# A change to a kernel

A Trainium2 kernel in Tile. Each change is traced through the code before it is run; then its result is given, and at the end why.

## The inputs

From the reference program:

~~~python
D_MODEL = 1024
BATCH = 1
SEQ = 512
DEPTH = 1
F_WIDTH = D_MODEL
F_GROUPS = 4
F_GROUP_DIM = F_WIDTH // F_GROUPS
M_WIDTH = 2 * D_MODEL
M_HEADS = 4
M_HEAD_DIM = M_WIDTH // M_HEADS
QKV_BLOCK = 4
CONV_K = 5
CHUNK = 128
N_BRANCHES = 2
EPS = 1e-6
IN_COLS = 2 * F_WIDTH + 3 * M_WIDTH + N_BRANCHES * D_MODEL
kernel_name = "hybrid_fnet_mlstm_gated_block"
_drawn_inputs = setup_inputs
def setup_inputs(seed: int = 0) -> dict:
    key = jax.random.key(seed)
    ks = jax.random.split(key, 24)
    def nrm(k, shape, scale):
        return jax.random.normal(k, shape, jnp.float32) * scale
    gate_in = 3 * M_WIDTH
    f_bias = jnp.broadcast_to(jnp.linspace(3.0, 6.0, M_HEADS, dtype=jnp.float32), (DEPTH, M_HEADS))
    nb = M_WIDTH // QKV_BLOCK
    return {
        "x": nrm(ks[0], (BATCH, SEQ, D_MODEL), 1.0),
        "norm_w": 1.0 + nrm(ks[1], (DEPTH, D_MODEL), 0.02),
        "w_in": nrm(ks[2], (DEPTH, D_MODEL, IN_COLS), D_MODEL ** -0.5),
        "w_fourier": nrm(ks[3], (DEPTH, F_WIDTH, D_MODEL), F_WIDTH ** -0.5),
        "conv_w": nrm(ks[4], (DEPTH, CONV_K, M_WIDTH), CONV_K ** -0.5),
        "conv_b": nrm(ks[5], (DEPTH, M_WIDTH), 0.02),
        "w_q": nrm(ks[6], (DEPTH, nb, QKV_BLOCK, QKV_BLOCK), QKV_BLOCK ** -0.5),
        "w_k": nrm(ks[7], (DEPTH, nb, QKV_BLOCK, QKV_BLOCK), QKV_BLOCK ** -0.5),
        "w_v": nrm(ks[8], (DEPTH, nb, QKV_BLOCK, QKV_BLOCK), QKV_BLOCK ** -0.5),
        "w_igate_fwd": nrm(ks[9], (DEPTH, gate_in, M_HEADS), 0.1 * gate_in ** -0.5),
        "b_igate_fwd": nrm(ks[10], (DEPTH, M_HEADS), 0.1),
        "w_fgate_fwd": nrm(ks[11], (DEPTH, gate_in, M_HEADS), 0.1 * gate_in ** -0.5),
        "b_fgate_fwd": f_bias + nrm(ks[12], (DEPTH, M_HEADS), 0.01),
        "w_igate_bwd": nrm(ks[13], (DEPTH, gate_in, M_HEADS), 0.1 * gate_in ** -0.5),
        "b_igate_bwd": nrm(ks[14], (DEPTH, M_HEADS), 0.1),
        "w_fgate_bwd": nrm(ks[15], (DEPTH, gate_in, M_HEADS), 0.1 * gate_in ** -0.5),
        "b_fgate_bwd": f_bias + nrm(ks[16], (DEPTH, M_HEADS), 0.01),
        "hnorm_w": 1.0 + nrm(ks[17], (DEPTH, M_WIDTH), 0.02),
        "skip_w": 1.0 + nrm(ks[18], (DEPTH, M_WIDTH), 0.02),
        "w_mlstm": nrm(ks[19], (DEPTH, M_WIDTH, D_MODEL), M_WIDTH ** -0.5),
        "w_out": nrm(ks[20], (DEPTH, D_MODEL, D_MODEL), D_MODEL ** -0.5),
        "final_norm_w": 1.0 + nrm(ks[21], (D_MODEL,), 0.02),
    }
def setup_inputs(seed=0):
    import zlib
    import numpy as np
    out = dict(_drawn_inputs(seed))
    spreads = {}
    factors = {'norm_w': 3.095,
     'conv_b': 3.349,
     'w_igate_fwd': 3.915,
     'b_igate_fwd': 64.0,
     'w_fgate_fwd': 8.0,
     'w_igate_bwd': 3.878,
     'b_igate_bwd': 26.019,
     'w_fgate_bwd': 8.0,
     'hnorm_w': 53.285,
     'skip_w': 25.273,
     'final_norm_w': 7.58}
    for name, (base, spread) in spreads.items():
        noise = np.random.default_rng([zlib.crc32(name.encode()), seed]).standard_normal(out[name].shape)
        drawn = base * np.exp(spread * noise) if base else spread * noise
        out[name] = __import__('jax').numpy.asarray(drawn.astype(out[name].dtype))
    for name, factor in factors.items():
        out[name] = (out[name] * factor).astype(out[name].dtype)
    return out
~~~

## The kernel

This version passes the check below. Parts that the changes do not touch are left out, as marked.

~~~python
from contextlib import ExitStack
import concourse.bass as bass
import concourse.tile as tile
from concourse import mybir
from concourse._compat import with_exitstack
F32 = mybir.dt.float32
F32R = mybir.dt.float32r
AF = mybir.ActivationFunctionType
ALU = mybir.AluOpType
AX = mybir.AxisListType
S = 512
D = 1024
P = 128
NH = 4
EPS = 1e-6
NRAW = 3
NWARM = 10
FROM_PSUM = 8
Z_FIRST = 2
Z_EARLY = 3
Z_FILL = 1
O_POOL = (0, 1, 2, 3)
Z_POOL = (0, 1)
CONV0 = 3
CLAG = 5
GP0 = 3
FOLD_AT = 3
XML0 = 2
GLAG = 4
def XML_ENG(gp, ve, i):
    return gp if i >= XML0 else ve
UNORM = 4
V_NW, V_CB, V_CW, V_HN, V_SK = 0, 8, 24, 104, 120
V_WQ, V_WV, V_WK, V_WKR, V_END = 136, 200, 264, 328, 584
C_ID, C_MASK, C_BSEL, C_SEL, C_END = 0, 128, 160, 168, 296
F_CC, F_ST, F_ROW, F_END = 0, 514, 1026, 1155
@with_exitstack
def hybrid_block(ctx: ExitStack, tc, xT, xn, units, vecs, gates, gbias, consts, dft, fnw, out):
    nc = tc.nc
    te, ve, se, gp = nc.tensor, nc.vector, nc.scalar, nc.gpsimd
    top = ctx.enter_context(tc.tile_pool(name="top", bufs=1))
    ps = ctx.enter_context(tc.tile_pool(name="ps", bufs=4, space=bass.MemoryType.PSUM))
    count = [0]
    def tl(tag, shape, dtype=F32, bufs=1):
        count[0] += 1
        return top.tile(shape, dtype, tag=tag, name=f"{tag}_{count[0]}", bufs=bufs)
    def bank(tag, cols=512, rows=P):
        count[0] += 1
        return ps.tile([rows, cols], F32, tag=tag, name=f"{tag}_{count[0]}", bufs=4)
    def t2k(dtype=F32, cols=S):
        return tl("t2k", [P, cols], dtype, bufs=3)
    def hi_of(dst, src, scale=1.0):
        se.activation(dst, src, AF.Copy, scale=scale)
    def lo_of(eng, dst, src, hi):
        eng.tensor_tensor(out=dst, in0=src, in1=hi.bitcast(F32), op=ALU.subtract)
    def mm3(acc, wh, wl, xh, xl, start, stop):
        te.matmul(acc, wh, xh, start=start, stop=False)
        te.matmul(acc, wh, xl, start=False, stop=False)
        te.matmul(acc, wl, xh, start=False, stop=stop)
    nunits = units.shape[0]
    raws, split = {}, {}
    state = {"raw": 0, "split": 0, "next": 0}
    def fetch():
        i = state["raw"]
        if i < nunits:
            raws[i] = tl("raw", [P, 1024], bufs=NRAW)
            nc.sync.dma_start(raws[i], units[i])
            state["raw"] += 1
    def raw_unit(i):
        while state["raw"] <= i:
            fetch()
        return raws.pop(i)
    def prepare(eng=None):
        i = state["split"]
        if i < nunits - 8:
            r = raw_unit(i)
            hi = tl("whi", [P, 1024], F32R, bufs=2)
            lo = tl("wlo", [P, 1024], F32R, bufs=2)
            hi_of(hi, r)
            lo_of(eng or ve, lo, r, hi)
            split[i] = (hi, lo)
            state["split"] += 1
            fetch()
    def unit(eng=None, ahead=1):
        i = state["next"]
        while state["split"] < min(i + 1 + ahead, nunits - 8):
            prepare(eng)
        state["next"] += 1
        return split.pop(i)
    ones = tl("ones", [P, P])
# ... lines 91 to 96 left out
    for n in range(NWARM):
        te.matmul(junk[:, 0:P], ones, ones, start=True, stop=True)
    vc = tl("vecs", [P, V_WKR])
    def col(o):
        return vc[:, o : o + 1]
    xt2 = [tl(t, [P, 2, S]) for t in ("so0", "so1", "sz0", "sz1")]
    xt = [xt2[k // 2][:, k % 2, :] for k in range(8)]
    nc.sync.dma_start(vc[:, 0:8], vecs[:, 0:8])
    nc.sync.dma_start(xt[0], xT[0])
    raws[0] = tl("raw", [P, 1024], bufs=NRAW)
    state["raw"] = state["split"] = 1
    split[0] = (tl("whi", [P, 1024], F32R, bufs=2), tl("wlo", [P, 1024], F32R, bufs=2))
    for n in range(2):
        hs = slice(n * S, (n + 1) * S)
        nc.sync.dma_start(raws[0][:, hs], units[0][:, hs])
        hi_of(split[0][0][:, hs], raws[0][:, hs])
        lo_of(ve, split[0][1][:, hs], raws[0][:, hs], split[0][0][:, hs])
    for k in range(1, 8):
        nc.sync.dma_start(xt[k], xT[k])
    fetch()
    nc.sync.dma_start(vc[:, 8:V_WKR], vecs[:, 8:V_WKR])
    wkr = tl("a_col", [P, 16, 4, 4])
    nc.sync.dma_start(wkr, vecs[:, V_WKR:V_END].rearrange("p (i c d) -> p i c d", i=16, c=4))
    ident_c = tl("consts", [P, C_END])
    nc.sync.dma_start(ident_c, consts)
    ident = ident_c[:, C_ID : C_ID + P]
    mask = ident_c[:, C_MASK : C_MASK + 32]
    grep = {}
    for n, t in enumerate(("sa5", "sb5", "sa6", "sb6", "sa7", "sb7")):
        j, half = n // 2, n % 2
        grep[j, half] = tl(t, [P, 8, 16, 4])
        nc.sync.dma_start(grep[j, half], gates[:, j, 8 * half : 8 * half + 8].rearrange("p i (g d) -> p i g d", d=4))
    fetch()
    h_hi = [tl(f"hhi{k}", [P, 2, S], F32R) for k in range(4)]
    h_lo = [tl(f"hlo{k}", [P, 2, S], F32R) for k in range(4)]
    def hv(t, k):
        return t[k // 2][:, k % 2, :]
    def wview(name):
        return vc[:, name : name + 64].rearrange("p (i d) -> p i d", i=16)
    xw_hi = [tl(f"sa{8 + k}", [P, S], F32R) for k in range(8)]
    xw_lo = [tl(f"sb{8 + k}", [P, S], F32R) for k in range(8)]
    for k in range(8):
        hi_of(xw_hi[k], xt[k], scale=col(V_NW + k))
        ve.scalar_tensor_tensor(out=xw_lo[k], in0=xt[k], scalar=col(V_NW + k), in1=xw_hi[k].bitcast(F32),
                                op0=ALU.mult, op1=ALU.subtract)
    sqs = []
    for g in range(2):
        part = []
        for k in range(4):
            sq = tl(f"{('sa', 'sb')[g]}{k}", [P, S])
            if g == 0:
                gp.tensor_tensor(out=sq, in0=xt[k], in1=xt[k], op=ALU.mult)
            else:
                se.activation(sq, xt[4 + k], AF.Square)
            part.append(sq)
        for k in range(1, 4):
            (gp, ve)[g].tensor_tensor(out=part[0], in0=part[0], in1=part[k], op=ALU.add)
        sqs.append(part[0])
    w_gate = [tl(f"wf{j}", [P, 16, 32], F32R) for j in range(2)]
    m4 = tl("m4", [P, 16, 4])
    prod = tl("em_r", [P, 16, 4, 4])
    ve.tensor_tensor(out=prod, in0=wkr, in1=wview(V_WQ).unsqueeze(2).to_broadcast([P, 16, 4, 4]), op=ALU.mult)
    ve.tensor_reduce(out=m4, in_=prod, axis=AX.X, op=ALU.add)
    ve.tensor_scalar(out=m4, in0=m4, scalar1=float(512.0 ** -0.5), scalar2=None, op0=ALU.mult)
    def fold_gates():
        folds = [tl("sa4", [P, 2, 16, 16]), tl("sb4", [P, 1, 16, 16])]
        for j, off in enumerate((V_WQ, V_WK, V_WV)):
            dst = folds[j // 2][:, j % 2]
            for half in range(2):
                hs = slice(8 * half, 8 * half + 8)
                g = grep[j, half]
                gp.tensor_tensor(out=g, in0=g, in1=wview(off)[:, hs].unsqueeze(2).to_broadcast([P, 8, 16, 4]), op=ALU.mult)
                ve.tensor_reduce(out=dst[:, hs, :], in_=g, axis=AX.X, op=ALU.add)
        f = folds[0]
        ve.tensor_tensor(out=f[:, 0], in0=f[:, 0], in1=f[:, 1], op=ALU.add)
        for j in range(2):
            src = folds[j][:, 0]
            se.activation(w_gate[j][:, :, 0:16], src, AF.Copy)
            ve.tensor_tensor(out=w_gate[j][:, :, 16:32], in0=src, in1=w_gate[j][:, :, 0:16].bitcast(F32), op=ALU.subtract)
    gate_ps = bank("wk", rows=32)
    pending = []
    xm, xc = {}, {}
    def gate_mm(item, last):
        i, ops = item
        n = 0
        for j, (h, l) in enumerate(ops):
            for r in (h, l):
                te.matmul(gate_ps, w_gate[j][:, i, :], r, start=i == 0 and n == 0, stop=last and n == 3)
                n += 1
    rb = tl("vblk", [P, S])
    def norm_rows():
        ssq = bank("wk", cols=4)
        for b in range(4):
            for g in range(2):
                te.matmul(ssq[:, b : b + 1], sqs[g][:, b * P : (b + 1) * P], ones[:, 0:1], start=g == 0, stop=g == 1)
        rc = tl("rc", [P, 4])
        ve.tensor_scalar(out=rc, in0=ssq, scalar1=1.0 / D, scalar2=EPS, op0=ALU.mult, op1=ALU.add)
        gp.tensor_tensor(out=rc, in0=rc, in1=mhalf[:, 0:1].to_broadcast([P, 4]), op=ALU.pow)
        diag = tl("sa1", [P, 4, P])
        ve.tensor_tensor(out=diag, in0=ident.unsqueeze(1).to_broadcast([P, 4, P]),
                         in1=rc.unsqueeze(2).to_broadcast([P, 4, P]), op=ALU.mult)
        rbp = bank("wk")
        te.matmul(rbp, ones, diag.rearrange("p b c -> p (b c)"), start=True, stop=True)
        se.activation(rb, rbp, AF.Copy)
    def norm_h(ks):
        for k in ks:
            t = xt[k]
            gp.tensor_tensor(out=t, in0=t, in1=rb, op=ALU.mult)
            hi_of(hv(h_hi, k), t, scale=col(V_NW + k))
            ve.scalar_tensor_tensor(out=hv(h_lo, k), in0=t, scalar=col(V_NW + k), in1=hv(h_hi, k).bitcast(F32),
                                    op0=ALU.mult, op1=ALU.subtract)
    slots = ["phi", "plo", "vhi", "vlo"]
    def conv(i, src):
        cv = t2k()
        cw = [col(V_CW + 5 * i + k) for k in range(5)]
        se.activation(cv, src, AF.Identity, scale=cw[2], bias=col(V_CB + i))
        for k, o, s in ((0, slice(2, 512), slice(0, 510)), (1, slice(1, 512), slice(0, 511)),
                        (3, slice(0, 511), slice(1, 512)), (4, slice(0, 510), slice(2, 512))):
            ve.scalar_tensor_tensor(out=cv[:, o], in0=src[:, s], scalar=cw[k], in1=cv[:, o], op0=ALU.mult, op1=ALU.add)
        if i % 6 < 4:
            xmh, xml, xch, xcl = (tl(f"{slots[i % 6]}{n}", [P, S], F32R) for n in range(4))
        else:
            pr = [tl(f"{('so', 'sz')[i % 6 - 4]}{n}", [P, 2, S], F32R) for n in range(2)]
            xmh, xml, xch, xcl = pr[0][:, 0, :], pr[0][:, 1, :], pr[1][:, 0, :], pr[1][:, 1, :]
        hi_of(xmh, src)
        lo_of(XML_ENG(gp, ve, i), xml, xm[i], xmh)
        xc[i] = tl(f"sb{i}", [P, S])
        se.activation(xc[i], cv, AF.Silu)
        hi_of(xch, xc[i])
        lo_of(ve, xcl, xc[i], xch)
        pending.append((i, ((xch, xcl), (xmh, xml))))
    def proj(eng=None):
        wh, wl = unit(eng)
        acc = bank("acc")
        for k in range(8):
            ks = slice(k * P, (k + 1) * P)
            mm3(acc, wh[:, ks], wl[:, ks], hv(h_hi, k), hv(h_lo, k), k == 0, k == 7)
        return acc
    sz = []
    def z_unit(d):
        if not sz:
            z2 = [tl(f"sz{n}", [P, 2, S]) for n in range(2)]
            sz.extend(z2[n // 2][:, n % 2, :] for n in range(4))
        acc = proj(gp if d in Z_POOL else ve)
        se.activation(sz[d], acc, AF.Silu)
    late = []
    for i in range(16):
        wh, wl = unit(eng=gp if i >= GP0 else ve)
        acc = bank("acc")
        for k in range(8):
            ks = slice(k * P, (k + 1) * P)
            xh, xl = (xw_hi[k], xw_lo[k]) if i < UNORM else (hv(h_hi, k), hv(h_lo, k))
            mm3(acc, wh[:, ks], wl[:, ks], xh, xl, k == 0, k == 7)
        if i == 0:
            norm_rows()
        xm[i] = tl(f"sa{i}", [P, S])
        if i < UNORM:
            ve.tensor_tensor(out=xm[i], in0=acc, in1=rb, op=ALU.mult)
        else:
            se.activation(xm[i], acc, AF.Copy)
        if i in (1, 2):
            norm_h(range(4 * i - 4, 4 * i))
        if i == FOLD_AT:
            fold_gates()
        late.append((i, xm[i] if i < FROM_PSUM else acc))
        if i >= CONV0 and late:
            conv(*late.pop(0))
        while len(late) > CLAG:
            conv(*late.pop(0))
        if i >= FROM_PSUM - 1:
            while late:
                conv(*late.pop(0))
        while len(pending) > (GLAG if i < FROM_PSUM else 2):
            gate_mm(pending.pop(0), False)
    for d in range(Z_FIRST):
        z_unit(d)
    while pending:
        item = pending.pop(0)
        gate_mm(item, not pending)
    a_col = tl("a_col", [P, 4, 64])
    em_r = tl("em_r", [P, S], F32R)
    mx_r = tl("mx_r", [P, S], F32R)
    bsel = tl("bsel", [P, 8], F32R)
# ... lines 280 to 294 left out
        se.activation(e, e, AF.Exp, scale=-1.0)
        ve.tensor_scalar(out=u, in0=e, scalar1=1.0, scalar2=None, op0=ALU.add)
        ve.scalar_tensor_tensor(out=w, in0=u, scalar=-1.0, in1=e, op0=ALU.add, op1=ALU.subtract)
        se.activation(u, u, AF.Ln)
        ve.scalar_tensor_tensor(out=w, in0=z, scalar=0.0, in1=w, op0=ALU.min, op1=ALU.add)
        ve.tensor_tensor(out=w, in0=w, in1=u, op=ALU.subtract)
        fc = e
        ve.tensor_tensor_scan(out=fc, data0=ones[0:64, 0:1].to_broadcast([64, S]), data1=w, initial=0.0,
                              op0=ALU.mult, op1=ALU.add)
        a, mx = u, z
        ve.tensor_tensor(out=a, in0=ig, in1=fc, op=ALU.subtract)
        ve.tensor_tensor_scan(out=mx, data0=a, data1=a, initial=0.0, op0=ALU.max, op1=ALU.max)
        ve.tensor_tensor(out=fc, in0=fc, in1=mx, op=ALU.add)
        an, mxn, mn = s5, s0, s4
        for dst, srct in ((an, a), (mxn, mx), (mn, fc)):
            ve.tensor_copy(dst[0:32, :], srct[0:32, :])
            ve.tensor_copy(dst[32:64, ::-1], srct[32:64, :])
        for dst, srct in ((mx_r, mxn), (em_r, mn)):
# ... lines 313 to 316 left out
    def gate_cols(an):
        tp = bank("acc", cols=256)
        for b in range(4):
            te.transpose(tp[:, b * 64 : (b + 1) * 64], an[:, b * P : (b + 1) * P], ident[0:64, 0:64])
        ve.tensor_copy(a_col.rearrange("p b r -> p (b r)"), tp)
    ones_r = tl("ones_r", [P, 1], F32R)
    se.activation(ones_r, ones[:, 0:1], AF.Copy)
    u_hi, u_lo = {}, {}
    rows = gate_chain()
    for h in range(NH):
        c0 = 4 * h
        mb = tl("t2k", [P, 4, 32, 4], bufs=3)
        vb = tl("vblk", [P, 4, 32, 4])
        mh = tl("mhi", [P, 4, P], F32R)
        ml = tl("mlo", [P, 4, P], F32R)
        mk = mask.unsqueeze(1).unsqueeze(3).to_broadcast([P, 4, 32, 4])
        gp.tensor_tensor(out=mb, in0=m4[:, c0 : c0 + 4, :].unsqueeze(2).to_broadcast([P, 4, 32, 4]), in1=mk, op=ALU.mult)
        gp.tensor_tensor(out=vb, in0=wview(V_WV)[:, c0 : c0 + 4, :].unsqueeze(2).to_broadcast([P, 4, 32, 4]), in1=mk, op=ALU.mult)
        mbf = mb.rearrange("p i n c -> p i (n c)")
        vbf = vb.rearrange("p i n c -> p i (n c)")
        hi_of(mh, mbf)
        lo_of(ve, ml, mbf, mh)
        xh, xl, qh, ql = [], [], [], []
        for d in range(4):
            a_, b_ = tl(f"phi{d}", [P, S], F32R), tl(f"plo{d}", [P, S], F32R)
            hi_of(a_, xc[c0 + d])
            lo_of(ve, b_, xc[c0 + d], a_)
            xh.append(a_)
            xl.append(b_)
        for d in range(4):
            acc = bank("wk")
            mm3(acc, mh[:, d, :], ml[:, d, :], xh[d], xl[d], True, True)
            a_, b_ = tl(f"vhi{d}", [P, S], F32R), tl(f"vlo{d}", [P, S], F32R)
            hi_of(a_, acc)
            lo_of(ve, b_, acc, a_)
            qh.append(a_)
            ql.append(b_)
        def decay():
            ws = [tl(f"wf{b}", [P, 640]) for b in range(4)]
            for dr in range(2):
                bc = bank("acc")
                te.matmul(bc, bsel[:, 4 * dr + h : 4 * dr + h + 1].to_broadcast([P, P]), mx_r, start=True, stop=True)
                for b in range(4):
                    n = (b + 1) * P
                    o, s = (slice(n, 640), slice(b * P, S)) if dr == 0 else (slice(0, n), slice(0, n))
                    r = 32 * dr + h
                    se.activation(ws[b][:, o], bc[:, s], AF.Exp, scale=-1.0, bias=a_col[:, b, r : r + 1])
            for b in range(4):
                n = (b + 1) * P
                blk = ws[b][:, n : n + P]
                gp.affine_select(out=blk, in_=blk, compare_op=ALU.is_ge, fill=0.0, base=0,
                                 pattern=[[1, P]], channel_multiplier=-1)
                blk = ws[b][:, n - P : n]
                gp.affine_select(out=blk, in_=blk, compare_op=ALU.is_ge, fill=0.0, base=0,
                                 pattern=[[-1, P]], channel_multiplier=1)
            return ws
# ... lines 373 to 388 left out
        ops = [bank("acc") for _ in range(4)]
        def o_unit(n):
            wh, wl = unit(eng=gp if n in O_POOL else ve)
            for k2 in range(2):
                k = 2 * n + k2
                for t in range(4):
                    ts = slice(t * P, (t + 1) * P)
                    ks = slice(k2 * S, (k2 + 1) * S)
                    te.matmul(ops[t], hv(h_hi, k)[:, ts], wh[:, ks], start=k == 0, stop=False)
                    te.matmul(ops[t], hv(h_hi, k)[:, ts], wl[:, ks], start=False, stop=False)
                    te.matmul(ops[t], hv(h_lo, k)[:, ts], wh[:, ks], start=False, stop=k == 7)
        o_unit(0)
        so2 = [tl(f"so{n}", [P, 2, S]) for n in range(2)]
        so = [so2[t // 2][:, t % 2, :] for t in range(4)]
        def o_gate():
            for t in range(4):
                se.activation(so[t], ops[t], AF.Sigmoid)
        for b in range(4):
            n = (b + 1) * P
            ve.tensor_tensor(out=ws[b][:, 0:n], in0=sps[b][:, 0:n], in1=ws[b][:, 0:n], op=ALU.mult)
            ve.tensor_tensor(out=ws[b][:, n:640], in0=sps[b][:, n - P : S], in1=ws[b][:, n:640], op=ALU.mult)
        sf, sb_ = t2k(), t2k()
        for eng, acc, first, rest, off in ((ve, sf, 0, (1, 2, 3), P), (gp, sb_, 3, (2, 1, 0), 0)):
            for b in rest:
# ... lines 413 to 415 left out
                if b == rest[0]:
# ... lines 417 to 419 left out
                    eng.tensor_copy(acc[:, keep], ws[first][:, keepw])
                    fr = slice(2 * P, 640) if off else slice(0, n)
                    eng.tensor_tensor(out=acc[:, rng], in0=ws[first][:, fr], in1=ws[b][:, wr], op=ALU.add)
                else:
                    eng.tensor_tensor(out=acc[:, rng], in0=acc[:, rng], in1=ws[b][:, wr], op=ALU.add)
        o_unit(1)
        rs = []
        for dr, acc in enumerate((sf, sb_)):
            em = tl(("mhi", "mlo")[dr], [P, S])
            bc = bank("wk")
            te.matmul(bc, bsel[:, 4 * dr + h : 4 * dr + h + 1].to_broadcast([P, P]), em_r, start=True, stop=True)
            se.activation(em, bc, AF.Exp, scale=-1.0)
            sh, sl = tl(f"vhi{3 - dr}", [P, S], F32R), tl(f"vlo{3 - dr}", [P, S], F32R)
            hi_of(sh, acc)
            lo_of(ve, sl, acc, sh)
            den = bank("wk")
            for part, rr in enumerate((sh, sl)):
                te.matmul(den, ones_r[:, 0:1].to_broadcast([P, P]), rr, start=part == 0, stop=part == 1)
            r = t2k()
            se.activation(r, den, AF.Abs)
            ve.tensor_tensor(out=r, in0=r, in1=em, op=ALU.max)
            ve.reciprocal(out=r, in_=r)
            rs.append(r)
        o_unit(2)
        whi, wlo = [], []
        for b in range(4):
            n = (b + 1) * P
            ve.tensor_tensor(out=ws[b][:, n:640], in0=rs[0][:, n - P : S], in1=ws[b][:, n:640], op=ALU.mult)
            ve.tensor_tensor(out=ws[b][:, 0:n], in0=rs[1][:, 0:n], in1=ws[b][:, 0:n], op=ALU.mult)
            ve.tensor_tensor(out=ws[b][:, n - P : n], in0=ws[b][:, n - P : n], in1=ws[b][:, n : n + P], op=ALU.add)
# ... lines 450 to 487 left out
        for d in range(4):
# ... lines 489 to 495 left out
            u_hi[c] = tl(f"sa{c}", [P, S], F32R)
            u_lo[c] = tl(f"sb{c}", [P, S], F32R)
            hi_of(u_hi[c], uu)
            lo_of(ve, u_lo[c], uu, u_hi[c])
    mg = []
    for j in range(8):
        acc = proj()
        t = tl(f"{('vhi', 'vlo')[j // 4]}{j % 4}", [P, S])
        se.activation(t, acc, AF.Sigmoid)
        mg.append(t)
    for j in range(8):
        acc = bank("acc")
        for half in range(2):
            wh, wl = unit()
            for k in range(8):
                c = 8 * half + k
                ks = slice(k * P, (k + 1) * P)
                mm3(acc, wh[:, ks], wl[:, ks], u_hi[c], u_lo[c], c == 0, c == 15)
        ve.tensor_tensor(out=mg[j], in0=acc, in1=mg[j], op=ALU.mult)
# ... lines 515 to 524 left out
    def stage1(g, xf):
        lv = tl(f"so{g % 2}", [P, 2, 2, 256])
        xe, xo = lv[:, 0], lv[:, 1]
        fe = tl(f"phi{g % 2}", [P, 2, 257])
        fo = tl(f"plo{g % 2}", [P, 2, 256])
        fwd, rev = xf[:, :, 1:256], xf[:, :, 511:256:-1]
        ve.tensor_tensor(out=xe[:, :, 1:256], in0=fwd, in1=rev, op=ALU.add)
        ve.tensor_tensor(out=xo[:, :, 1:256], in0=fwd, in1=rev, op=ALU.subtract)
        x0, xmid = xf[:, :, 0:1], xf[:, :, 256:257]
        gp.tensor_tensor(out=fe[:, :, 0:1], in0=x0, in1=xmid, op=ALU.add)
        gp.tensor_tensor(out=fe[:, :, 129:130], in0=x0, in1=xmid, op=ALU.subtract)
        gp.memset(fo[:, :, 0:1], 0.0)
        ve.tensor_tensor(out=fe[:, :, 1:128], in0=xe[:, :, 1:128], in1=xe[:, :, 255:128:-1], op=ALU.add)
        ve.tensor_tensor(out=fe[:, :, 130:257], in0=xe[:, :, 1:128], in1=xe[:, :, 255:128:-1], op=ALU.subtract)
        ve.tensor_tensor(out=fo[:, :, 1:128], in0=xo[:, :, 1:128], in1=xo[:, :, 255:128:-1], op=ALU.subtract)
        ve.tensor_tensor(out=fo[:, :, 128:255], in0=xo[:, :, 1:128], in1=xo[:, :, 255:128:-1], op=ALU.add)
        ve.tensor_copy(fe[:, :, 128:129], xe[:, :, 128:129])
        ve.tensor_copy(fo[:, :, 255:256], xo[:, :, 128:129])
        uv = tl(f"phi{2 + g % 2}", [P, 514])
        ul = tl("ul", [1, 129], bufs=2)
        p1 = bank("wk")
        for n, o in enumerate((0, 129)):
            for c in range(2):
                te.matmul(p1[:, 129 * n : 129 * n + 129], fe[:, c, o : o + P], d_ch[:, c, 0:129], start=c == 0, stop=c == 1)
        se.activation(uv[:, 0:258], p1[:, 0:258], AF.Copy)
        p2 = bank("wk")
        for n in range(2):
            for c in range(2):
                te.matmul(p2[:, P * n : P * n + P], fo[:, c, P * n : P * n + P], d_ch[:, c, 129:257], start=c == 0, stop=c == 1)
        for c in range(2):
            te.matmul(p2[0:1, 256:385], fe[:, c, 128:129], d_ch[:, c, 0:129], start=c == 0, stop=c == 1)
        se.activation(uv[:, 258:514], p2[:, 0:256], AF.Copy)
        ve.tensor_copy(ul, p2[0:1, 256:385])
        for n in range(2):
            gp.tensor_copy(mid[:, n, 32 * g : 32 * g + 1], uv[:, 129 * n + 128 : 129 * n + 129])
        gp.tensor_copy(mid_l[:, 32 * g : 32 * g + 1], ul[:, 128:129])
        return uv, ul
    ys = {}
    ev, od = d_pos[:, 0:129], d_pos[:, 129:257]
    def stage2(g, uv, ul):
        ab = bank("wk")
        te.matmul(ab[:, 0:257:2], uv[:, 0:128], ev, start=True, stop=False)
        te.matmul(ab[:, 0:257:2], ul[:, 0:128], d_row, start=False, stop=True)
        te.matmul(ab[:, 1:256:2], uv[:, 129:257], od, start=True, stop=True)
        te.matmul(ab[:, 258:511:2], uv[:, 258:386], d_pos[:, 257:384], start=True, stop=True)
        te.matmul(ab[:, 257:512:2], uv[:, 386:514], d_pos[:, 384:512], start=True, stop=True)
        bsb = tl(("mhi", "mlo")[g % 2], [P, 255])
        se.activation(bsb, ab[:, 257:512], AF.Copy)
        for n, (o1, o2) in enumerate(((ALU.subtract, ALU.add), (ALU.add, ALU.subtract))):
            y = tl(f"sa{2 * g + n}", [P, S])
            ve.tensor_tensor(out=y[:, 1:256], in0=ab[:, 1:256], in1=bsb, op=o1)
            ve.tensor_tensor(out=y[:, 511:256:-1], in0=ab[:, 1:256], in1=bsb, op=o2)
            ve.tensor_copy(y[:, 0:257:256], ab[:, 0:257:256])
            ys[2 * g + n] = y
# ... lines 579 to 589 left out
    for g in range(4):
        xf = tl(f"sz{g % 2}", [P, 2, S])
        for n in range(2):
            acc = proj()
            se.activation(xf[:, n, :], acc, AF.Copy)
        xfs[g] = xf
        if g > 0:
            uvs[g - 1] = stage1(g - 1, xfs.pop(g - 1))
        if g > 1:
            stage2(g - 2, *uvs.pop(g - 2))
    f_hi, f_lo = {}, {}
    for n, j in enumerate((0, 2, 4, 6, 1, 3, 5, 7)):
        acc = proj()
        s_ = t2k()
        se.activation(s_, acc, AF.Silu)
        if n == 0:
            uvs[3] = stage1(3, xfs.pop(3))
        if n == 1:
            stage2(2, *uvs.pop(2))
        if n == 2:
            stage2(3, *uvs.pop(3))
            middle()
        y = ys.pop(j)
        ve.tensor_tensor(out=y, in0=y, in1=s_, op=ALU.mult)
# ... lines 614 to 617 left out
    m_hi, m_lo = [], []
    fn = tl("sz0", [P, D])
    nc.sync.dma_start(fn, fnw)
    for j in range(8):
        acc = proj()
        ga = t2k()
        se.activation(ga, acc, AF.Sigmoid)
        wh, wl = unit()
        acc = bank("acc")
        for k in range(8):
            ks = slice(k * P, (k + 1) * P)
            mm3(acc, wh[:, ks], wl[:, ks], f_hi[k], f_lo[k], k == 0, k == 7)
        ve.tensor_tensor(out=ga, in0=acc, in1=ga, op=ALU.mult)
        ve.tensor_tensor(out=ga, in0=ga, in1=mg[j], op=ALU.add)
# ... lines 632 to 662 left out
        for half in range(2):
# ... lines 664 to 667 left out
        ts = slice(t * P, (t + 1) * P)
        zs = []
        for half in range(2):
# ... lines 671 to 684 left out
        gp.tensor_tensor(out=r, in0=ss[:, 0:1], in1=ss[:, 1:2], op=ALU.add)
        gp.tensor_scalar(out=r, in0=r, scalar1=1.0 / D, scalar2=EPS, op0=ALU.mult, op1=ALU.add)
        gp.tensor_tensor(out=r, in0=r, in1=mhalf, op=ALU.pow)
        se.activation(zs[0], zs[0], AF.Copy, scale=r)
        ve.tensor_scalar(out=zs[1], in0=zs[1], scalar1=r, scalar2=None, op0=ALU.mult)
        for half in range(2):
            nc.sync.dma_start(out[ts, half * S : (half + 1) * S], zs[half])
def _layouts(inputs):
    import numpy as np
    w_in = np.asarray(inputs["w_in"])[0]
    def cols(c0, n=128, perm=None):
        idx = np.arange(c0, c0 + n) if perm is None else perm
        return w_in[:, idx].reshape(8, 128, n).transpose(1, 0, 2).reshape(128, 8 * n)
    def moving(w, c0):
        return [w[2 * i * 128 : (2 * i + 2) * 128, c0 : c0 + 512].reshape(2, 128, 512).transpose(1, 0, 2).reshape(128, 1024)
                for i in range(4)]
    fperm = []
    for g in range(4):
        fperm.append(256 * g + np.arange(128))
        fperm.append(256 * g + np.concatenate([[128], np.arange(255, 128, -1)]))
    us = [cols(2048 + 128 * i) for i in range(16)]
    for h in range(4):
        z = [cols(4096 + 512 * h + 128 * d) for d in range(4)]
        early = Z_EARLY if h == 0 else 0
        us += z[:early] + moving(w_in, 6144 + 512 * h) + z[early:]
    us += [cols(9216 + 128 * j) for j in range(8)]
    wm = np.asarray(inputs["w_mlstm"])[0]
    for j in range(8):
        for half in range(2):
            us.append(wm[1024 * half : 1024 * half + 1024, 128 * j : 128 * j + 128]
                      .reshape(8, 128, 128).transpose(1, 0, 2).reshape(128, 1024))
# ... lines 716 to 723 left out
    units = np.stack(us)
    x = np.asarray(inputs["x"])[0]
    xT = x.T.reshape(8, 128, 512)
    def per_ch(v):
        return np.asarray(v).reshape(-1, 128).T
    def blk(w):
        return np.asarray(w)[0].reshape(16, 128, 4).transpose(1, 0, 2).reshape(128, 64)
# ... lines 731 to 735 left out
    gates = np.stack([np.repeat(gw[2048 * j : 2048 * j + 2048].reshape(512, 4, 16).transpose(0, 2, 1).reshape(512, 64), 4, axis=0).reshape(16, 128, 64).transpose(1, 0, 2)
                      for j in range(3)], axis=1)
# ... lines 738 to 744 left out
    for dr in range(2):
# ... lines 746 to 766 left out
def kernel(**inputs):
# ... lines 768 to 771 left out
    arrays, args = {}, []
    for name, a in _layouts(inputs):
        a = np.ascontiguousarray(a)
        arrays[f"in_{name}_dram"] = a
        args.append(nc.dram_tensor(f"in_{name}_dram", a.shape, mybir.dt.from_np(a.dtype), kind="ExternalInput").ap())
    args.append(nc.dram_tensor("out_0_dram", (S, D), F32, kind="ExternalOutput").ap())
# ... lines 778 to 782 left out
~~~

## The check

Each version is built for the chip and then run in the instruction-level simulator with its race detector on. The run must end, and the outputs must be finite and agree with the reference within bounds. A version can fail by a data race, a semaphore race, a deadlock, NaN or inf, wrong values, a read of memory that it has not written, or a refusal by the build. The simulator fills memory that was never written with NaN and refuses most reads of bytes that still belong to an earlier tile. Tile gives a tile its slot at its first write; tiles of one tag take their slots in the order in which the code first writes them, while other ready work may be reordered; a deadlock over slots is found when the kernel is built.

## Change 1, to the kernel above

~~~diff
--- before.py
+++ after.py
@@ -15,21 +15,34 @@
 EPS = 1e-6
 NRAW = 3
 NWARM = 10
-FROM_PSUM = 8
-Z_FIRST = 2
-Z_EARLY = 3
+FROM_PSUM = 12
+SQ_ACT = 8
+Z_FIRST = 3
+Z_EARLY = 4
 Z_FILL = 1
-O_POOL = (0, 1, 2, 3)
-Z_POOL = (0, 1)
-CONV0 = 3
-CLAG = 5
-GP0 = 3
-FOLD_AT = 3
-XML0 = 2
-GLAG = 4
+O_POOL = ()
+Z_POOL = ()
+CONV0 = 2
+CLAG = 2
+GP0 = 99
+FOLD_AT = 7
+SSQ_AT = (2, 4)
+RB_AT = (3, 2)
+LOAD_AT = 3
+Z_AT = ()
+ZS = 1
+NU0 = 2
+PARTS = 2
+XML0 = 99
+GLAG = 2
 def XML_ENG(gp, ve, i):
     return gp if i >= XML0 else ve
+def SQ_ADD(gp, ve):
+    return (gp if SQ_POOL else ve, ve)
 UNORM = 4
+SQ_POOL = 0
+FOLD_DVE = 0
+HN_DVE = ()
 V_NW, V_CB, V_CW, V_HN, V_SK = 0, 8, 24, 104, 120
 V_WQ, V_WV, V_WK, V_WKR, V_END = 136, 200, 264, 328, 584
 C_ID, C_MASK, C_BSEL, C_SEL, C_END = 0, 128, 160, 168, 296
@@ -53,8 +66,10 @@
         se.activation(dst, src, AF.Copy, scale=scale)
     def lo_of(eng, dst, src, hi):
         eng.tensor_tensor(out=dst, in0=src, in1=hi.bitcast(F32), op=ALU.subtract)
-    def mm3(acc, wh, wl, xh, xl, start, stop):
-        te.matmul(acc, wh, xh, start=start, stop=False)
+    def pin(ins, on=True):
+        return tc.keep_in_program_order(ins) if on else ins
+    def mm3(acc, wh, wl, xh, xl, start, stop, pinned=False):
+        pin(te.matmul(acc, wh, xh, start=start, stop=False), pinned)
         te.matmul(acc, wh, xl, start=False, stop=False)
         te.matmul(acc, wl, xh, start=False, stop=stop)
     nunits = units.shape[0]
@@ -99,21 +114,38 @@
     vc = tl("vecs", [P, V_WKR])
     def col(o):
         return vc[:, o : o + 1]
-    xt2 = [tl(t, [P, 2, S]) for t in ("so0", "so1", "sz0", "sz1")]
-    xt = [xt2[k // 2][:, k % 2, :] for k in range(8)]
+    xt = [tl(f"{('vhi', 'vlo')[k // 4]}{k % 4}", [P, S]) for k in range(8)]
     nc.sync.dma_start(vc[:, 0:8], vecs[:, 0:8])
-    nc.sync.dma_start(xt[0], xT[0])
-    raws[0] = tl("raw", [P, 1024], bufs=NRAW)
-    state["raw"] = state["split"] = 1
-    split[0] = (tl("whi", [P, 1024], F32R, bufs=2), tl("wlo", [P, 1024], F32R, bufs=2))
-    for n in range(2):
-        hs = slice(n * S, (n + 1) * S)
-        nc.sync.dma_start(raws[0][:, hs], units[0][:, hs])
-        hi_of(split[0][0][:, hs], raws[0][:, hs])
-        lo_of(ve, split[0][1][:, hs], raws[0][:, hs], split[0][0][:, hs])
-    for k in range(1, 8):
+    x_hi = [tl(f"hhi{k}", [P, 2, S], F32R) for k in range(4)]
+    x_lo = [tl(f"hlo{k}", [P, 2, S], F32R) for k in range(4)]
+    def hv(t, k):
+        return t[k // 2][:, k % 2, :]
+    def load_x(k):
         nc.sync.dma_start(xt[k], xT[k])
-    fetch()
+        hi_of(hv(x_hi, k), xt[k], scale=col(V_NW + k))
+        ve.scalar_tensor_tensor(out=hv(x_lo, k), in0=xt[k], scalar=col(V_NW + k), in1=hv(x_hi, k).bitcast(F32),
+                                op0=ALU.mult, op1=ALU.subtract)
+    def load_part(i, n):
+        if n == 0:
+            raws[i] = tl("raw", [P, 1024], bufs=NRAW)
+            if i < 2:
+                split[i] = (tl("whi", [P, 1024], F32R, bufs=2), tl("wlo", [P, 1024], F32R, bufs=2))
+            else:
+                split[i] = (tl("so0", [P, 1024], F32R), tl("so1", [P, 1024], F32R))
+        w = 1024 // PARTS
+        hs = slice(n * w, (n + 1) * w)
+        nc.sync.dma_start(raws[i][:, hs], units[i][:, hs])
+        hi_of(split[i][0][:, hs], raws[i][:, hs])
+        lo_of(ve, split[i][1][:, hs], raws[i][:, hs], split[i][0][:, hs])
+    state["raw"] = state["split"] = NU0
+    for n in range(PARTS):
+        for k in range(n * 8 // PARTS, (n + 1) * 8 // PARTS):
+            load_x(k)
+            if k == n * 8 // PARTS:
+                for i in range(NU0):
+                    load_part(i, n)
+    for i in range(NU0):
+        raws.pop(i)
     nc.sync.dma_start(vc[:, 8:V_WKR], vecs[:, 8:V_WKR])
     wkr = tl("a_col", [P, 16, 4, 4])
     nc.sync.dma_start(wkr, vecs[:, V_WKR:V_END].rearrange("p (i c d) -> p i c d", i=16, c=4))
@@ -121,36 +153,22 @@
     nc.sync.dma_start(ident_c, consts)
     ident = ident_c[:, C_ID : C_ID + P]
     mask = ident_c[:, C_MASK : C_MASK + 32]
-    grep = {}
-    for n, t in enumerate(("sa5", "sb5", "sa6", "sb6", "sa7", "sb7")):
-        j, half = n // 2, n % 2
-        grep[j, half] = tl(t, [P, 8, 16, 4])
-        nc.sync.dma_start(grep[j, half], gates[:, j, 8 * half : 8 * half + 8].rearrange("p i (g d) -> p i g d", d=4))
-    fetch()
-    h_hi = [tl(f"hhi{k}", [P, 2, S], F32R) for k in range(4)]
-    h_lo = [tl(f"hlo{k}", [P, 2, S], F32R) for k in range(4)]
-    def hv(t, k):
-        return t[k // 2][:, k % 2, :]
+    for n in range(2):
+        fetch()
     def wview(name):
         return vc[:, name : name + 64].rearrange("p (i d) -> p i d", i=16)
-    xw_hi = [tl(f"sa{8 + k}", [P, S], F32R) for k in range(8)]
-    xw_lo = [tl(f"sb{8 + k}", [P, S], F32R) for k in range(8)]
-    for k in range(8):
-        hi_of(xw_hi[k], xt[k], scale=col(V_NW + k))
-        ve.scalar_tensor_tensor(out=xw_lo[k], in0=xt[k], scalar=col(V_NW + k), in1=xw_hi[k].bitcast(F32),
-                                op0=ALU.mult, op1=ALU.subtract)
     sqs = []
     for g in range(2):
         part = []
         for k in range(4):
             sq = tl(f"{('sa', 'sb')[g]}{k}", [P, S])
-            if g == 0:
+            if 4 * g + k >= 8 - SQ_ACT:
+                se.activation(sq, xt[4 * g + k], AF.Square)
+            else:
                 gp.tensor_tensor(out=sq, in0=xt[k], in1=xt[k], op=ALU.mult)
-            else:
-                se.activation(sq, xt[4 + k], AF.Square)
             part.append(sq)
         for k in range(1, 4):
-            (gp, ve)[g].tensor_tensor(out=part[0], in0=part[0], in1=part[k], op=ALU.add)
+            (SQ_ADD(gp, ve)[g]).tensor_tensor(out=part[0], in0=part[0], in1=part[k], op=ALU.add)
         sqs.append(part[0])
     w_gate = [tl(f"wf{j}", [P, 16, 32], F32R) for j in range(2)]
     m4 = tl("m4", [P, 16, 4])
@@ -158,14 +176,20 @@
     ve.tensor_tensor(out=prod, in0=wkr, in1=wview(V_WQ).unsqueeze(2).to_broadcast([P, 16, 4, 4]), op=ALU.mult)
     ve.tensor_reduce(out=m4, in_=prod, axis=AX.X, op=ALU.add)
     ve.tensor_scalar(out=m4, in0=m4, scalar1=float(512.0 ** -0.5), scalar2=None, op0=ALU.mult)
+    grep = {}
+    def load_gates():
+        for n, t in enumerate(("sa13", "sb13", "sa14", "sb14", "sa15", "sb15")):
+            j, half = n // 2, n % 2
+            grep[j, half] = tl(t, [P, 8, 16, 4])
+            pin(nc.sync.dma_start(grep[j, half], gates[:, j, 8 * half : 8 * half + 8].rearrange("p i (g d) -> p i g d", d=4)))
     def fold_gates():
-        folds = [tl("sa4", [P, 2, 16, 16]), tl("sb4", [P, 1, 16, 16])]
+        folds = [tl("sa12", [P, 2, 16, 16]), tl("sb12", [P, 1, 16, 16])]
         for j, off in enumerate((V_WQ, V_WK, V_WV)):
             dst = folds[j // 2][:, j % 2]
             for half in range(2):
                 hs = slice(8 * half, 8 * half + 8)
                 g = grep[j, half]
-                gp.tensor_tensor(out=g, in0=g, in1=wview(off)[:, hs].unsqueeze(2).to_broadcast([P, 8, 16, 4]), op=ALU.mult)
+                pin((ve if FOLD_DVE else gp).tensor_tensor(out=g, in0=g, in1=wview(off)[:, hs].unsqueeze(2).to_broadcast([P, 8, 16, 4]), op=ALU.mult))
                 ve.tensor_reduce(out=dst[:, hs, :], in_=g, axis=AX.X, op=ALU.add)
         f = folds[0]
         ve.tensor_tensor(out=f[:, 0], in0=f[:, 0], in1=f[:, 1], op=ALU.add)
@@ -183,29 +207,24 @@
             for r in (h, l):
                 te.matmul(gate_ps, w_gate[j][:, i, :], r, start=i == 0 and n == 0, stop=last and n == 3)
                 n += 1
-    rb = tl("vblk", [P, S])
+    rb = tl("rb", [P, S])
+    rc = tl("rc", [P, 4])
     def norm_rows():
         ssq = bank("wk", cols=4)
         for b in range(4):
             for g in range(2):
                 te.matmul(ssq[:, b : b + 1], sqs[g][:, b * P : (b + 1) * P], ones[:, 0:1], start=g == 0, stop=g == 1)
-        rc = tl("rc", [P, 4])
         ve.tensor_scalar(out=rc, in0=ssq, scalar1=1.0 / D, scalar2=EPS, op0=ALU.mult, op1=ALU.add)
         gp.tensor_tensor(out=rc, in0=rc, in1=mhalf[:, 0:1].to_broadcast([P, 4]), op=ALU.pow)
+        return rc
+    def norm_bcast():
         diag = tl("sa1", [P, 4, P])
         ve.tensor_tensor(out=diag, in0=ident.unsqueeze(1).to_broadcast([P, 4, P]),
                          in1=rc.unsqueeze(2).to_broadcast([P, 4, P]), op=ALU.mult)
         rbp = bank("wk")
         te.matmul(rbp, ones, diag.rearrange("p b c -> p (b c)"), start=True, stop=True)
         se.activation(rb, rbp, AF.Copy)
-    def norm_h(ks):
-        for k in ks:
-            t = xt[k]
-            gp.tensor_tensor(out=t, in0=t, in1=rb, op=ALU.mult)
-            hi_of(hv(h_hi, k), t, scale=col(V_NW + k))
-            ve.scalar_tensor_tensor(out=hv(h_lo, k), in0=t, scalar=col(V_NW + k), in1=hv(h_hi, k).bitcast(F32),
-                                    op0=ALU.mult, op1=ALU.subtract)
-    slots = ["phi", "plo", "vhi", "vlo"]
+    slots = ["phi", "plo", "so", "vhi", "vlo"]
     def conv(i, src):
         cv = t2k()
         cw = [col(V_CW + 5 * i + k) for k in range(5)]
@@ -213,62 +232,69 @@
         for k, o, s in ((0, slice(2, 512), slice(0, 510)), (1, slice(1, 512), slice(0, 511)),
                         (3, slice(0, 511), slice(1, 512)), (4, slice(0, 510), slice(2, 512))):
             ve.scalar_tensor_tensor(out=cv[:, o], in0=src[:, s], scalar=cw[k], in1=cv[:, o], op0=ALU.mult, op1=ALU.add)
-        if i % 6 < 4:
-            xmh, xml, xch, xcl = (tl(f"{slots[i % 6]}{n}", [P, S], F32R) for n in range(4))
+        if i % 5 == 2:
+            pr = [tl(f"so{n}", [P, 2, S], F32R) for n in range(2)]
+            xmh, xml, xch, xcl = pr[0][:, 0, :], pr[0][:, 1, :], pr[1][:, 0, :], pr[1][:, 1, :]
         else:
-            pr = [tl(f"{('so', 'sz')[i % 6 - 4]}{n}", [P, 2, S], F32R) for n in range(2)]
-            xmh, xml, xch, xcl = pr[0][:, 0, :], pr[0][:, 1, :], pr[1][:, 0, :], pr[1][:, 1, :]
+            xmh, xml, xch, xcl = (tl(f"{slots[i % 5]}{n}", [P, S], F32R) for n in range(4))
         hi_of(xmh, src)
-        lo_of(XML_ENG(gp, ve, i), xml, xm[i], xmh)
+        lo_of(XML_ENG(gp, ve, i), xml, src, xmh)
         xc[i] = tl(f"sb{i}", [P, S])
         se.activation(xc[i], cv, AF.Silu)
         hi_of(xch, xc[i])
         lo_of(ve, xcl, xc[i], xch)
         pending.append((i, ((xch, xcl), (xmh, xml))))
-    def proj(eng=None):
+    def proj(eng=None, hook=None):
         wh, wl = unit(eng)
         acc = bank("acc")
         for k in range(8):
+            if hook and k in hook:
+                hook[k]()
             ks = slice(k * P, (k + 1) * P)
-            mm3(acc, wh[:, ks], wl[:, ks], hv(h_hi, k), hv(h_lo, k), k == 0, k == 7)
+            mm3(acc, wh[:, ks], wl[:, ks], hv(x_hi, k), hv(x_lo, k), k == 0, k == 7, bool(hook and k in hook))
         return acc
+    def evac(dst, acc, func=None):
+        ve.tensor_tensor(out=dst, in0=acc, in1=rb, op=ALU.mult)
+        if func:
+            se.activation(dst, dst, func)
     sz = []
+    def new_sz():
+        z2 = [tl(f"sz{n}", [P, 2, S]) for n in range(2)]
+        sz.extend(z2[n // 2][:, n % 2, :] for n in range(4))
     def z_unit(d):
         if not sz:
-            z2 = [tl(f"sz{n}", [P, 2, S]) for n in range(2)]
-            sz.extend(z2[n // 2][:, n % 2, :] for n in range(4))
-        acc = proj(gp if d in Z_POOL else ve)
-        se.activation(sz[d], acc, AF.Silu)
-    late = []
+            new_sz()
+        evac(sz[d], proj(gp if d in Z_POOL else ve), AF.Silu)
+    late, late_ev = [], []
+    order = [("z", d) for d in range(ZS)]
     for i in range(16):
-        wh, wl = unit(eng=gp if i >= GP0 else ve)
-        acc = bank("acc")
-        for k in range(8):
-            ks = slice(k * P, (k + 1) * P)
-            xh, xl = (xw_hi[k], xw_lo[k]) if i < UNORM else (hv(h_hi, k), hv(h_lo, k))
-            mm3(acc, wh[:, ks], wl[:, ks], xh, xl, k == 0, k == 7)
-        if i == 0:
-            norm_rows()
-        xm[i] = tl(f"sa{i}", [P, S])
-        if i < UNORM:
-            ve.tensor_tensor(out=xm[i], in0=acc, in1=rb, op=ALU.mult)
+        order += [("z", d) for d, at in Z_AT if at == i] + [("x", i)]
+    for n, (kind, i) in enumerate(order):
+        acc = proj(gp if n >= GP0 else ve, {SSQ_AT[1]: norm_rows} if n == SSQ_AT[0] else {RB_AT[1]: norm_bcast} if n == RB_AT[0] else None)
+        if kind == "z":
+            if not sz:
+                new_sz()
+            late_ev.append((sz[i], acc, AF.Silu))
         else:
-            se.activation(xm[i], acc, AF.Copy)
-        if i in (1, 2):
-            norm_h(range(4 * i - 4, 4 * i))
-        if i == FOLD_AT:
+            xm[i] = tl(f"sa{i}", [P, S])
+            late_ev.append((xm[i], acc, None))
+        if n >= RB_AT[0]:
+            while late_ev:
+                evac(*late_ev.pop(0))
+        if kind == "x":
+            late.append((i, xm[i]))
+        if n == LOAD_AT:
+            load_gates()
+        if n == FOLD_AT:
             fold_gates()
-        late.append((i, xm[i] if i < FROM_PSUM else acc))
-        if i >= CONV0 and late:
+        if n >= CONV0 and late:
             conv(*late.pop(0))
-        while len(late) > CLAG:
-            conv(*late.pop(0))
-        if i >= FROM_PSUM - 1:
+        if kind == "x" and i >= FROM_PSUM - 1:
             while late:
                 conv(*late.pop(0))
         while len(pending) > (GLAG if i < FROM_PSUM else 2):
             gate_mm(pending.pop(0), False)
-    for d in range(Z_FIRST):
+    for d in range(ZS + len(Z_AT), Z_FIRST):
         z_unit(d)
     while pending:
         item = pending.pop(0)
@@ -319,21 +345,22 @@
         for b in range(4):
             te.transpose(tp[:, b * 64 : (b + 1) * 64], an[:, b * P : (b + 1) * P], ident[0:64, 0:64])
         ve.tensor_copy(a_col.rearrange("p b r -> p (b r)"), tp)
-    ones_r = tl("ones_r", [P, 1], F32R)
-    se.activation(ones_r, ones[:, 0:1], AF.Copy)
+    half = tl("half", [P, 2, 2])
+    gp.memset(half, 0.0)
+    for dr in range(2):
+        gp.memset(half[:, dr, dr : dr + 1], 1.0)
+    half_r = tl("half_r", [P, 2, P], F32R)
+    se.activation(half_r.rearrange("p r (j m) -> p r j m", j=2), half.unsqueeze(3).to_broadcast([P, 2, 2, 64]), AF.Copy)
     u_hi, u_lo = {}, {}
     rows = gate_chain()
     for h in range(NH):
         c0 = 4 * h
         mb = tl("t2k", [P, 4, 32, 4], bufs=3)
-        vb = tl("vblk", [P, 4, 32, 4])
         mh = tl("mhi", [P, 4, P], F32R)
         ml = tl("mlo", [P, 4, P], F32R)
         mk = mask.unsqueeze(1).unsqueeze(3).to_broadcast([P, 4, 32, 4])
         gp.tensor_tensor(out=mb, in0=m4[:, c0 : c0 + 4, :].unsqueeze(2).to_broadcast([P, 4, 32, 4]), in1=mk, op=ALU.mult)
-        gp.tensor_tensor(out=vb, in0=wview(V_WV)[:, c0 : c0 + 4, :].unsqueeze(2).to_broadcast([P, 4, 32, 4]), in1=mk, op=ALU.mult)
         mbf = mb.rearrange("p i n c -> p i (n c)")
-        vbf = vb.rearrange("p i n c -> p i (n c)")
         hi_of(mh, mbf)
         lo_of(ve, ml, mbf, mh)
         xh, xl, qh, ql = [], [], [], []
@@ -351,6 +378,9 @@
             lo_of(ve, b_, acc, a_)
             qh.append(a_)
             ql.append(b_)
+        vb = tl("mhi", [P, 4, 32, 4])
+        gp.tensor_tensor(out=vb, in0=wview(V_WV)[:, c0 : c0 + 4, :].unsqueeze(2).to_broadcast([P, 4, 32, 4]), in1=mk, op=ALU.mult)
+        vbf = vb.rearrange("p i n c -> p i (n c)")
         def decay():
             ws = [tl(f"wf{b}", [P, 640]) for b in range(4)]
             for dr in range(2):
@@ -394,15 +424,15 @@
                 for t in range(4):
                     ts = slice(t * P, (t + 1) * P)
                     ks = slice(k2 * S, (k2 + 1) * S)
-                    te.matmul(ops[t], hv(h_hi, k)[:, ts], wh[:, ks], start=k == 0, stop=False)
-                    te.matmul(ops[t], hv(h_hi, k)[:, ts], wl[:, ks], start=False, stop=False)
-                    te.matmul(ops[t], hv(h_lo, k)[:, ts], wh[:, ks], start=False, stop=k == 7)
+                    te.matmul(ops[t], hv(x_hi, k)[:, ts], wh[:, ks], start=k == 0, stop=False)
+                    te.matmul(ops[t], hv(x_hi, k)[:, ts], wl[:, ks], start=False, stop=False)
+                    te.matmul(ops[t], hv(x_lo, k)[:, ts], wh[:, ks], start=False, stop=k == 7)
         o_unit(0)
         so2 = [tl(f"so{n}", [P, 2, S]) for n in range(2)]
         so = [so2[t // 2][:, t % 2, :] for t in range(4)]
         def o_gate():
             for t in range(4):
-                se.activation(so[t], ops[t], AF.Sigmoid)
+                se.activation(so[t], ops[t], AF.Sigmoid, scale=rc[:, t : t + 1])
         for b in range(4):
             n = (b + 1) * P
             ve.tensor_tensor(out=ws[b][:, 0:n], in0=sps[b][:, 0:n], in1=ws[b][:, 0:n], op=ALU.mult)
@@ -423,23 +453,27 @@
                 else:
                     eng.tensor_tensor(out=acc[:, rng], in0=acc[:, rng], in1=ws[b][:, wr], op=ALU.add)
         o_unit(1)
-        rs = []
+        em, bc, den = tl("phi2", [P, S]), bank("wk"), bank("wk")
+        halves = [slice(0, 64), slice(64, 128)]
+        bw = tl("plo2", [P, 2, 64], F32R)
+        se.activation(bw, bsel.bitcast(F32).rearrange("p (r i) -> p r i", r=2)[:, :, h : h + 1].to_broadcast([P, 2, 64]), AF.Copy)
+        te.matmul(bc, bw.rearrange("p r m -> p (r m)"), em_r, start=True, stop=True)
         for dr, acc in enumerate((sf, sb_)):
-            em = tl(("mhi", "mlo")[dr], [P, S])
-            bc = bank("wk")
-            te.matmul(bc, bsel[:, 4 * dr + h : 4 * dr + h + 1].to_broadcast([P, P]), em_r, start=True, stop=True)
-            se.activation(em, bc, AF.Exp, scale=-1.0)
             sh, sl = tl(f"vhi{3 - dr}", [P, S], F32R), tl(f"vlo{3 - dr}", [P, S], F32R)
             hi_of(sh, acc)
             lo_of(ve, sl, acc, sh)
-            den = bank("wk")
             for part, rr in enumerate((sh, sl)):
-                te.matmul(den, ones_r[:, 0:1].to_broadcast([P, P]), rr, start=part == 0, stop=part == 1)
-            r = t2k()
-            se.activation(r, den, AF.Abs)
-            ve.tensor_tensor(out=r, in0=r, in1=em, op=ALU.max)
-            ve.reciprocal(out=r, in_=r)
-            rs.append(r)
+                te.matmul(den, half_r[:, dr, :], rr,
+                          start=dr == 0 and part == 0, stop=dr == 1 and part == 1)
+        se.activation(em, bc, AF.Exp, scale=-1.0)
+        r = t2k()
+        se.activation(r, den, AF.Abs)
+        ve.tensor_tensor(out=r, in0=r, in1=em, op=ALU.max)
+        ve.reciprocal(out=r, in_=r)
+        rs = [tl(t, [P, S]) for t in ("phi3", "plo3")]
+        for dr in range(2):
+            for hp in halves:
+                se.activation(rs[dr][hp], r[halves[dr]], AF.Copy)
         o_unit(2)
         whi, wlo = [], []
         for b in range(4):
@@ -499,9 +533,8 @@
             lo_of(ve, u_lo[c], uu, u_hi[c])
     mg = []
     for j in range(8):
-        acc = proj()
         t = tl(f"{('vhi', 'vlo')[j // 4]}{j % 4}", [P, S])
-        se.activation(t, acc, AF.Sigmoid)
+        evac(t, proj(), AF.Sigmoid)
         mg.append(t)
     for j in range(8):
         acc = bank("acc")
@@ -541,7 +574,7 @@
         ve.tensor_copy(fe[:, :, 128:129], xe[:, :, 128:129])
         ve.tensor_copy(fo[:, :, 255:256], xo[:, :, 128:129])
         uv = tl(f"phi{2 + g % 2}", [P, 514])
-        ul = tl("ul", [1, 129], bufs=2)
+        ul = tl(("half_r", "em_r")[g % 2], [1, 129])
         p1 = bank("wk")
         for n, o in enumerate((0, 129)):
             for c in range(2):
@@ -590,8 +623,7 @@
     for g in range(4):
         xf = tl(f"sz{g % 2}", [P, 2, S])
         for n in range(2):
-            acc = proj()
-            se.activation(xf[:, n, :], acc, AF.Copy)
+            evac(xf[:, n, :], proj())
         xfs[g] = xf
         if g > 0:
             uvs[g - 1] = stage1(g - 1, xfs.pop(g - 1))
@@ -599,9 +631,8 @@
             stage2(g - 2, *uvs.pop(g - 2))
     f_hi, f_lo = {}, {}
     for n, j in enumerate((0, 2, 4, 6, 1, 3, 5, 7)):
-        acc = proj()
         s_ = t2k()
-        se.activation(s_, acc, AF.Silu)
+        evac(s_, proj(), AF.Silu)
         if n == 0:
             uvs[3] = stage1(3, xfs.pop(3))
         if n == 1:
@@ -619,9 +650,8 @@
     fn = tl("sz0", [P, D])
     nc.sync.dma_start(fn, fnw)
     for j in range(8):
-        acc = proj()
         ga = t2k()
-        se.activation(ga, acc, AF.Sigmoid)
+        evac(ga, proj(), AF.Sigmoid)
         wh, wl = unit()
         acc = bank("acc")
         for k in range(8):
@@ -702,10 +732,16 @@
     for g in range(4):
         fperm.append(256 * g + np.arange(128))
         fperm.append(256 * g + np.concatenate([[128], np.arange(255, 128, -1)]))
-    us = [cols(2048 + 128 * i) for i in range(16)]
+    us = [cols(4096 + 128 * d) for d in range(ZS)]
+    zc = ZS + len(Z_AT)
+    for i in range(16):
+        us += [cols(4096 + 128 * d) for d, at in Z_AT if at == i] + [cols(2048 + 128 * i)]
     for h in range(4):
         z = [cols(4096 + 512 * h + 128 * d) for d in range(4)]
         early = Z_EARLY if h == 0 else 0
+        if h == 0:
+            us += z[zc:early] + moving(w_in, 6144) + z[early:]
+            continue
         us += z[:early] + moving(w_in, 6144 + 512 * h) + z[early:]
     us += [cols(9216 + 128 * j) for j in range(8)]
     wm = np.asarray(inputs["w_mlstm"])[0]
~~~

### Trace

1. The diff, hunk by hunk.
 - Constants: `RB_AT = (3, 2)`, `SSQ_AT = (2, 4)`, `CONV0 = 2`, `ZS = 1`, `NU0 = 2`, `PARTS = 2`, and the Pool options are turned off.
 - `pin` and the `pinned` argument of `mm3`: order only.
 - Load: `xt` moves to tags vhi0..vlo3; `x_hi`/`x_lo` take hhi/hlo; units 0 and 1 are split in halves.
 - The gate loads move into `load_gates` (sa13..sb15), and the folds to sa12/sb12.
 - `norm_rows`/`norm_bcast` become hooks inside `proj`; `rb` and `rc` get their own tags; `norm_h` is gone.
 - `conv` uses five slots and reads `src`.
 - The main loop runs over `order`, with `late_ev` and `evac`.
 - Heads: `half_r` replaces `ones_r`, `vb` goes to mhi, `em`/`rs`/`bw` go to phi/plo, and `rc` is the sigmoid scale.
 - Tail: `proj` results pass through `evac`; `ul` takes half_r/em_r; `_layouts` puts one z unit first.

2. Load. `state["raw"] = state["split"] = NU0` is 2. Part n=0 runs `load_x(0)`, `load_part(0,0)`, `load_part(1,0)`, `load_x(1..3)`; part n=1 does the same from k=4, with columns 512:1024. All eight `xt` and both halves of units 0 and 1 are written. `col(V_NW + k)` reads vc columns 0..7, loaded before. The two fetches then bring raws 2 and 3; tag raw has 3 slots, and raw 3 takes the slot freed after unit 0's split. Nothing is read unwritten here.

3. Unit sequence. Call 0 of `unit` needs split ≥ 2, already so, and pops 0. Call 1 needs 3 and prepares unit 2, whose whi slot is unit 0's, released by the matmuls of call 0, which come earlier. The cycle closes.
 With ZS=1, units begin z0, x0, x1, ..., x15. That matches `us = [cols(4096 + 128 * d) for d in range(ZS)]` followed by the x columns. After the loop, `z_unit(1)` and `z_unit(2)` take the next two, and `z[zc:early]` is z[1:4], which agrees with `Z_EARLY = 4` as far as the printed lines go.

4. Main loop by hand. `order` is n=0: ("z",0); n=1: ("x",0); n=2: ("x",1); n=3: ("x",2).
 - n=0: `proj` fills an acc bank; `late_ev` = [sz[0]]. 0 ≥ 3 is false, so there is no evac.
 - n=1: `xm[0] = tl("sa0", ...)`; `late_ev` = [sz0, xm0]; 1 ≥ 3 is false. `late` = [(0, xm[0])]; `n >= CONV0` is 1 ≥ 2, false.
 - n=2: the hook runs `norm_rows` at k=4. `xm[1]` is made; `late_ev` = [sz0, xm0, xm1]. `if n >= RB_AT[0]` is 2 ≥ 3, false, so no evac runs. `late` = [(0, xm[0]), (1, xm[1])]. Then `if n >= CONV0 and late: conv(*late.pop(0))` is 2 ≥ 2 with `late` non-empty, so `conv(0, xm[0])` is issued.
 - n=3: the hook runs `norm_bcast` at k=2 and writes `rb`; afterwards `evac(xm[0], acc)` writes xm[0] for the first time.

5. Question: does anything write xm[0] before `conv(0, xm[0])`? Its first statement is `se.activation(cv, src, AF.Identity, scale=cw[2], bias=col(V_CB + i))` with src = xm[0]; four tap operations, `hi_of(xmh, src)` and `lo_of(..., xml, src, xmh)` follow, all reading it.
 The only writer of xm[0] is `ve.tensor_tensor(out=dst, in0=acc, in1=rb, op=ALU.mult)` in `evac`, reached only from `while late_ev: evac(...)`, which is guarded by n ≥ 3. The previous kernel wrote `xm[i]` in the same trip, before `late.append`; that pairing is gone.
 Dependencies follow the traced order, so the later write cannot serve as a producer for the earlier read; it would instead have to wait for the read.

6. What the read meets. A tile takes its slot at its first write. At n=2 the xm[0] tile has no write, so it holds no slot and no bytes of its own. In the traced order the sa0 slot belongs to the square `part[0]`, which `norm_rows` reads. Whatever address is resolved, the bytes either belong to the earlier tile or were never written under this name. This is a read of unwritten memory on every schedule, since the trip numbers are fixed at trace time.

7. Later trips. At n=3, xm[0..2] are evacuated before `conv(1, xm[1])`, and at n=4, xm[3] is written before `conv(2, xm[2])`. The fault is therefore confined to i=0, and it comes first in program order.

8. The hooks otherwise. `sqs[0]` in sa0 is read by `ssq` at n=2, and xm[0]'s write comes at n=3. `diag` in sa1 is first written at n=3 k=2, and xm[1], although named earlier, is first written after it; by first-write order sa1 goes square, diag, xm[1]. Four acc banks are open at the end of n=3 (z0, x0, x1, x2), exactly the 4 buffers, and their evacuation needs `rb`, which uses a wk bank. `ssq` and `rbp` use wk, so no cycle appears. Matmuls of the hook interleave with an open acc group, but in other banks, so `first_mm` clears nothing of it; the Trainium skill's PSUM page makes that clear per bank and quadrant.

9. Gates. `load_gates` at n=3 writes sa13..sb15, and `fold_gates` at n=7 reads them. Convs have filled `pending` beyond 2 by n=4 (conv 0, 1, 2 at n=2, 3, 4), so `gate_mm(pending.pop(0), False)` runs at n=4, before `fold_gates` at n=7. Question: is `w_gate` written by then? `w_gate[j]` is written only in `fold_gates`. At n=4 `pending` has 3 items against GLAG=2, so a matmul reads `w_gate[0][:, 0, :]` unwritten. This is a second fault of the same kind, later in the trace. In the old code `fold_gates` ran at i=3, before any gate matmul.

10. Heads. `half_r[:, dr, :]` has ones in the 64 columns of half dr, so `den` accumulates both directions in one group: start on the first matmul, stop on the fourth. `bw` picks bsel columns h and 4+h, giving the same halves for `em`. The copies `rs[dr][hp]` move 64-partition blocks that start at 0 or 64, on ScalarE from SBUF. sf, sb_ and r occupy the three t2k slots. `em` in phi2 and `rs` in phi3/plo3 follow xh/xl of the same tags, whose last readers sit partly in left-out lines.

11. Scale algebra. Products with unnormalised x times `rb` give normalised columns; the o gate uses `rc` per token as scale, since tokens lie on partitions there. That is consistent.

12. Weighing. Two reads of unwritten tiles are fixed by trip counts: xm[0] in conv 0 at n=2, and `w_gate` at n=4. The first is met first and does not depend on any unseen line. A refusal or a slot failure at build time is a possible form of the same event, but the nature of the event is a read before any write. The forecast is that the version fails on that read.

Verdict before the run: it reads memory that it has not written, or goes out of bounds (chance of passing: 3 in 100).

### Result

The version read memory that it had not written, or went out of bounds.

~~~text
RuntimeError: Attempt to read data for sbuf tensor sa0_54_237 (id: 55) accessed memory that's uninitialized
~~~

## Trying a fix

Step 5 found it: sa0 in `sa0_54_237` is the tag of xm[0], read by conv 0 at n=2 before its evac at n=3. Step 9's early gate matmul also needs curing; `CONV0 = 5` moves convs 0, 1, 2 to n=5, 6, 7, behind both writers.

~~~diff
--- before.py
+++ after.py
@@ -23,5 +23,5 @@
 O_POOL = ()
 Z_POOL = ()
-CONV0 = 2
+CONV0 = 5
 CLAG = 2
 GP0 = 99
~~~

Conv 0 now follows its evac, and `pending` first exceeds 2 at n=7, after `fold_gates`. The new risk is n=12: convs 7 to 11 join gates 5 and 6, seven items for five slots. Convs 10 and 11 wait for gate matmuls that the code writes later but that are already ready; the first kernel overfilled its slots likewise and passed. The tag moves around left-out head lines remain the main doubt. Chance of passing: 83 in 100.

The patched version passed the check.

The run confirms that nothing is read unwritten with `CONV0 = 5`, including after the overfill at n=12; the patched version was not run on a chip. It cures both faults. It gives up the early start: conv 0 begins three trips later, and five convs bunch at n=12. "behind both writers" is loose to the point of false: convs 0 and 1 precede `fold_gates` at n=7; only the first gate matmul must follow it.

## Why change 1 failed

The deciding rule is that in Tile most reads of a tile, these included, need an earlier write of that tile in program order; it comes from the code and the message. Trip numbers are fixed when the Python runs, so no schedule avoids the read.

Before the change `xm[i]` was written in its own trip, ahead of `late.append`, and `fold_gates` ran at i=3, before any gate matmul.

A chip would be harmed too (not run): `conv` consumes the value before the code computes it, so channel block 0 would be built from whatever the slot held.

The trace in hindsight. Steps 4 to 6 decided it, and the message's tag confirms them. Step 1 errs on a point that decides nothing: `rc` already had the tag `rc`, and only its `tl` call moves out of `norm_rows`; of the two, only `rb` gets a new tag, in place of `vblk`.

The second fault, in step 9, is also real in the printed code: `gate_mm` at n=4 reads `w_gate` before `fold_gates` at n=7. It comes later in the trace, and no run shows it alone.

Steps 3 and 10 rested partly on left-out lines. The pass of the patched version settles, for the simulator, the doubts about the unit order, the `half_r` group and the t2k and phi/plo slots of the heads, since the patch does not touch them.

To carry over. When a write is deferred into a queue that waits for a later loop trip, check by trip number that every read of the tile is issued after that write (naming the tile in a list such as `late` earlier is harmless), and that a separately guarded consumer such as a gate matmul also starts after its producer.
